# A change to a kernel

A Trainium2 kernel in raw Bass. Each change is traced through the code before it is run; then its result is given, and at the end why.

## The inputs

From the reference program:

~~~python
D_MODEL = 1024
BATCH = 1
SEQ = 4096
DEPTH = 1
DEC_BATCH = 1
DEC_SEQ = 32
PAST_LEN = 4096
CHUNK = 64
D_MIX = D_MODEL
D_A = D_MIX // 2
D_B = D_MIX - D_A
CONV_A = 3
CONV_B = 31
RMS_EPS = 1e-6
LN_EPS = 1e-5
D_IN = 4 * D_A + 3 * D_B
SPLITS = [D_A, 2 * D_A, 3 * D_A, 4 * D_A, 4 * D_A + D_B, 4 * D_A + 2 * D_B]
kernel_name = "hybrid_shortconv_conformerconv_stream_step"
_drawn_inputs = setup_inputs
def setup_inputs(seed: int = 0) -> dict:
    key = jax.random.key(seed)
    ks = jax.random.split(key, 14)
    f32 = jnp.float32
    return {
        "x_prompt": jax.random.normal(ks[0], (BATCH, SEQ, D_MODEL), f32),
        "x_sample": jax.random.normal(ks[1], (DEC_BATCH, DEC_SEQ, D_MODEL), f32),
        "state_conv_a": jax.random.normal(ks[2], (DEPTH, DEC_BATCH, CONV_A - 1, D_A), f32),
        "state_conv_b": 0.5 * jax.random.normal(ks[3], (DEPTH, DEC_BATCH, CONV_B - 1, D_B), f32),
        "norm_g": 1.0 + 0.02 * jax.random.normal(ks[4], (DEPTH, D_MODEL), f32),
        "w_in": jax.random.normal(ks[5], (DEPTH, D_MODEL, D_IN), f32) * D_MODEL ** -0.5,
        "conv_a_w": jax.random.normal(ks[6], (DEPTH, CONV_A, D_A), f32) * CONV_A ** -0.5,
        "conv_b_w": jax.random.normal(ks[7], (DEPTH, CONV_B, D_B), f32) * CONV_B ** -0.5,
        "conv_b_bias": 0.02 * jax.random.normal(ks[8], (DEPTH, D_B), f32),
        "ln_b_g": 1.0 + 0.02 * jax.random.normal(ks[9], (DEPTH, D_B), f32),
        "ln_b_b": 0.02 * jax.random.normal(ks[10], (DEPTH, D_B), f32),
        "w_out": jax.random.normal(ks[11], (DEPTH, D_MIX, D_MODEL), f32) * D_MIX ** -0.5,
        "final_norm_g": 1.0 + 0.02 * jax.random.normal(ks[12], (D_MODEL,), f32),
    }
def setup_inputs(seed=0):
    import zlib
    import numpy as np
    out = dict(_drawn_inputs(seed))
    spreads = {}
    factors = {'conv_b_bias': 6.37, 'ln_b_g': 8.0, 'ln_b_b': 8.0, 'final_norm_g': 2.888}
    for name, (base, spread) in spreads.items():
        noise = np.random.default_rng([zlib.crc32(name.encode()), seed]).standard_normal(out[name].shape)
        drawn = base * np.exp(spread * noise) if base else spread * noise
        out[name] = __import__('jax').numpy.asarray(drawn.astype(out[name].dtype))
    for name, factor in factors.items():
        out[name] = (out[name] * factor).astype(out[name].dtype)
    return out
~~~

## The kernel

This version passes the check below. Parts that the changes do not touch are left out, as marked.

~~~python
import concourse.bass as bass
from concourse import mybir
from contextlib import ExitStack
F32 = mybir.dt.float32
F32R = mybir.dt.float32r
I32 = mybir.dt.int32
ALU = mybir.AluOpType
ACT = mybir.ActivationFunctionType
P = 128
D = 1024
KC = D // P
DA = 512
JT = DA // P
SEQ, SAMPLE = 4096, 32
KA, KB = 3, 31
HA, HB = KA - 1, KB - 1
RMS_EPS, LN_EPS = 1e-6, 1e-5
RMS_SCALE = D ** -0.5
BLOCKS = 9
TB = 460
PAD = BLOCKS * TB - SEQ - SAMPLE
S0, P0 = PAD, PAD + SAMPLE
TOK = BLOCKS * TB
STAT_COLS = 4
STAT_ROWS = TB // STAT_COLS
HALF = KC // 2
HC = HALF * P
SECTION = {"h": 0, "b": 1, "c": 2, "z": 3, "a": 4, "g": 5, "zb": 6}
ORDER = [("ga", 0), ("zz", 0), ("hc", 0), ("ga", 1), ("bz", 0), ("hc", 1), ("bz", 1),
         ("ga", 2), ("zz", 1), ("hc", 2), ("ga", 3), ("bz", 2), ("hc", 3), ("bz", 3)]
G14 = len(ORDER)
UNITS = 5
PERIODS = UNITS * G14
II, III = G14, 4 * G14
PRODUCTS = 7 * (III - II)
# ... lines 36 to 72 left out
def numbered(ops):
    at, c = {}, 0
# ... lines 75 to 92 left out
VW, UW = 968, 928
VP, UP = HB + SAMPLE + HB, HA + SAMPLE + HA
BLK0 = TB - P0
# ... lines 96 to 108 left out
    before, after, end = {}, {}, {}
    for n in range(PERIODS):
        quota = tap_quota(n)
        before[n], after[n] = [], []
# ... lines 113 to 125 left out
OB = 512
# ... lines 127 to 132 left out
FIRST_BANK = [7, 6]
HI_ORDER = [0, 1, 3, 2, 4, 5, 6]
def build_program(nc, A):
    ctx = ExitStack()
    with ctx:
        def sb(name, shape, dt=F32, scope=ctx):
            return scope.enter_context(nc.sbuf_tensor(name, shape, dt))
# ... lines 140 to 143 left out
        def sem(name):
            return ctx.enter_context(nc.semaphore(name))
        conv_d = nc.dram_tensor("conv_spill", [DA, TOK], F32).ap()
# ... lines 147 to 149 left out
        forms_d = nc.dram_tensor("weight_forms", [G14, P, 8 * 2 * HC], F32).ap()
        ident = sb("ident", [P, P])
        mean_w, mean_w_f32 = sb_two("mean_w", [P, P])
        gain = sb("gain", [P, KC])
        wb = sb("conv_b_taps", [P, JT, KB])
        bias_b = sb("conv_b_bias_sb", [P, JT])
        wa = sb("conv_a_taps", [P, JT, KA])
        hist_b = sb("hist_b", [P, JT, HB])
        hist_a = sb("hist_a", [P, JT, HA])
        v_carry = sb("v_carry", [P, JT, HB])
        u_carry = sb("u_carry", [P, JT, HA])
        ln_g = sb("ln_g", [P, JT])
# ... lines 162 to 167 stand in the diff
        ssq = sb("row_mean_sq", [P, 2])
        mean_sq = sb("row_mean_sq_eps", [P, 2])
        rstd = sb("rstd", [P, 2])
        early = ExitStack()
        v = sb("v", [P, 2, VW], F32, early)
        acc = sb("conv_b_out", [P, 944], F32, early)
        sets = sb("sets", [P, 2, 4, TB], F32, early)
        ca = sb("conv_a_acc", [P, 2 * TB], F32, early)
# ... lines 176 to 178 left out
        xf, xf_f32 = sb_two("xf", [P, 7, 2 * HALF, TB], early)
        st = sb("x_raw", [P, 4, HALF, TB], F32, early)
        ring, ring_f32 = sb_two("w_ring", [P, 9, 2, HC], early)
# ... lines 182 to 192 left out
        cb1 = sb("conv_b_1", [P, JT, OB])
        hrow = sb("h_rows", [P, 2, D])
        raw = sb("x_rows_again", [P, 2, D])
        cb = [cb0, cb1]
        MIX = [mix1, mix2]
        MIX_F32 = [mix1_f32, mix2_f32]
        ps = ctx.enter_context(nc.psum_tensor("ps", [P, 8, 512], F32))
# ... lines 200 to 207 stand in the diff
            flat = xf_flat_f32 if f32 else xf_flat
            return flat[:, 2 * HC * a:2 * HC * b].rearrange("p (c l m) -> p c l m", c=b - a, l=2)
        def raw_weights(g, f):
            if g == 1:
                return ring_f32[:, 8, :, :] if f == 0 else row[:, :].rearrange("p (c m) -> p c m", c=2)
            at = (8 + f) * 2 * HC
            return xf_flat_f32[:, at:at + 2 * HC].rearrange("p (c m) -> p c m", c=2)
# ... lines 215 to 229 left out
        def out_pair(s):
            return ps[:, 2 * s:2 * s + 2, :].rearrange("p b t -> p (b t)")
        def slot_of(q):
            return (q + 4) % 9
# ... lines 234 to 249 stand in the diff
        x01_lo = sem("x01_lo")
        st_in = [sem(f"x_raw_in_{x}") for x in range(4)]
        rows_in = sem("x_row_in")
        row_sq = sem("x_row_squared")
        x_ms = sem("x_mean_square_eps")
# ... lines 255 to 261 left out
        xf_lo = sem("x_form_lo")
        x8_hi = sem("x8_hi")
# ... lines 264 to 270 stand in the diff
        ring_in = [sem(f"w_ring_in_{s}") for s in range(9)]
        tile_done = sem("tile_done")
        product_done = sem("product_done")
        half_done = sem("half_tile_done")
# ... lines 275 to 432 left out
        def _(sp):
            chan = lambda t: t.rearrange("(j p) k -> p j k", p=P)
            consts = [(wb[:, :, :], chan(A["conv_b_w"])), (wa[:, :, :], chan(A["conv_a_w"])),
# ... lines 436 to 448 stand in the diff
            def load_row(w, r):
# ... lines 450 to 452 left out
                need(sp, row_sq, 8 * (w - 1) + r)
                src = prompt_rows(2 * w + r // STAT_COLS)[:, r % STAT_COLS, :]
                sp.dma_start(row[0:STAT_ROWS, :], src).then_inc(rows_in, 16)
            def load_st(w, x):
                if w == 1:
                    sp.wait_ge(x01_lo, 8)
                else:
                    sp.wait_ge(xf_lo, 7 * (w - 1))
                src = A["xT"][2 * w + x // 2, :, x % 2].rearrange("p (k t) -> p k t", t=TB)
                sp.dma_start(st[:, x, :, :], src).then_inc(st_in[x], 16)
            def send_rstd(w, b):
                sp.wait_ge(x_rstd, stat_count(w, b) + 2)
                at = P * STAT_COLS * (2 * w + b)
                dst = rstd_d[0, at:at + TB].rearrange("(r c) -> r c", c=STAT_COLS)
                sp.dma_start(dst, x_rs[0:STAT_ROWS, STAT_COLS * b:STAT_COLS * (b + 1)]).then_inc(rstd_out, 16)
            def spread_rstd(w, b):
                sp.wait_ge(rstd_out, 16 * stat_count(w, b))
                need(sp, x_scaled, 8 * (stat_count(w, b) - 1))
                at = P * STAT_COLS * (2 * w + b)
# ... lines 472 to 487 left out
            def load_w(g):
# ... lines 489 to 492 left out
                for f in range(2):
                    src = A["w_in"][weight_tiles(g)[f]].rearrange("p (c m) -> p c m", c=2)
                    sp.dma_start(raw_weights(g, f), src).then_inc(w_in[f][g % 2], 16)
            def store_forms(g):
                dst = forms_d[g].rearrange("p (c l m) -> p c l m", c=8, l=2)
                sp.wait_ge(w_lo_w, 2 * g + 2)
                sp.dma_start(dst[:, 0:4], chunks(g, 0, 4).bitcast(F32)).then_inc(forms_out[0][g % 2], 16)
                sp.wait_ge(w_lo_s, 2 * g + 2)
                sp.dma_start(dst[:, 4:8], chunks(g, 4, 8).bitcast(F32)).then_inc(forms_out[1][g % 2], 16)
            def load_ring(g, c, slot):
                src = forms_d[g].rearrange("p (c l m) -> p c l m", c=8, l=2)
                sp.dma_start(ring[:, slot, :, :].bitcast(F32), src[:, c]).then_inc(ring_in[slot], 16)
            def load_form(q):
                g, i = q // 7 % G14, q % 7
                if q == 0:
                    for h in range(2):
                        for s in range(2):
                            sp.wait_ge(forms_out[h][s], 16 * 7)
                if 5 <= q < 9:
                    sp.wait_ge(tile_done, 4 * II)
                if q >= 9:
# ... lines 514 to 523 stand in the diff
                blocks = 1 if uu == 4 else 2
                cols = slice(2 * TB * uu, 2 * TB * uu + blocks * TB)
                if kind(n) == "bz":
                    sp.wait_ge(dve_made, DVE_AT[n, "z"])
                    sp.dma_start(outa_d[P * q:P * (q + 1), cols].rearrange("p (b t) -> p b t", t=TB),
                                 sets[:, s, QA:QA + blocks, :]).then_inc(spill_ab[s], 16)
                if kind(n) == "zz":
                    sp.wait_ge(act_made, ACT_AT[n, "A" if uu == 4 else "B"])
                    sp.dma_start(zb_d[2 * P * q:2 * P * q + P, cols].rearrange("p (b t) -> p b t", t=TB),
                                 sets[:, s, QA:QA + blocks, :]).then_inc(spill_ab[s], 16)
                    sp.wait_ge(act_made, ACT_AT[n, "D" if uu == 4 else "C"])
                    sp.dma_start(zb_d[2 * P * q + P:2 * P * (q + 1), cols].rearrange("p (b t) -> p b t", t=TB),
                                 sets[:, s, QD:QD + blocks, :]).then_inc(spill_dc[s], 16)
                if uu in (0, 4) and kind(n) in ("ga", "hc"):
                    stream = "sample" if uu == 0 else "prompt"
                    rows = slice(P * q, P * (q + 1))
                    if kind(n) == "ga":
                        job, at = JT * uu + q, SAMPLE if uu == 0 else TB
# ... lines 542 to 544 left out
                    else:
                        at = SAMPLE if uu == 0 else TB
                        sp.wait_ge(dve_made, DVE_AT[n, "u1s" if uu == 0 else "u1"])
                        sp.dma_start(A[f"new_a_{stream}"][rows, :], u[:, at:at + HA]).then_inc(u_state, 16)
            def store_conv(job):
# ... lines 550 to 555 left out
                else:
                    at = 2 * TB * uu
# ... lines 558 to 562 left out
            def load_wo(e):
                if e == 0:
                    sp.wait_ge(product_done, PRODUCTS)
                need(sp, wo_hi, e - 1)
                sp.dma_start(wo_f32[:, e, 1, :], A["w_out"][P * e:P * (e + 1), :]).then_inc(wo_in[e % 2], 16)
            def load_first(dst, dram, L, j, arrived):
                src = dram[P * j:P * (j + 1), ln_cols(L):ln_cols(L) + OB]
                sp.dma_start(dst[:, j, :], src).then_inc(arrived, 16)
            def first_loads(g, half):
# ... lines 572 to 577 left out
                if g == 4 and half == 0:
                    for s in range(2):
                        sp.wait_ge(spill_ab[s], ab_sent(2 * G14 + s))
                        sp.wait_ge(spill_dc[s], dc_sent(2 * G14 + s))
                if g in (4, 5):
# ... lines 583 to 588 stand in the diff
                sp.wait_ge(ln, ln_event(L - 2, LN_OPS))
                w = ln_width(L)
                src = conv_d.rearrange("(j p) t -> p j t", p=P)[:, :, bass.ds(ln_cols(L), w)]
                sp.dma_start(cb[s][:, :, 0:w], src).then_inc(cb_in[s], 16)
            def load_mix(L, s):
                if not isinstance(L, int) or L >= 2:
                    sp.wait_ge(out_done, RT * (L - 1))
                w = ln_width(L)
# ... lines 597 to 611 stand in the diff
            load_w(2)
            for dst, src in consts:
                sp.dma_start(dst, src).then_inc(const_in, 16)
# ... lines 615 to 628 left out
            for n in range(II, III):
                if n == II:
                    for q in range(5, 9):
                        load_form(q)
                for i in range(7):
                    if i == 0:
                        prepare_x(n, True)
                    if i == 1:
                        store_convs(n)
# ... lines 638 to 647 stand in the diff
                    load_wo(g)
                for c in range(4):
                    if c == 1:
# ... lines 651 to 658 stand in the diff
                if isinstance(R, int) and R == SAMPLE_ROWS:
                    return A[f"{name}_sample"]
                return A[f"{name}_prompt"][bass.ds(P * R, P), :]
            def load_residual(R, s, rows):
                need(sp, h_done, R - 1)
                src = rows_of(R, "x")
                sp.dma_start(raw[0:rows, s, :], src).then_inc(res_in[s], 16)
            def store_y(R, s, rows):
                sp.wait_ge(y_done, R + 1)
                sp.dma_start(rows_of(R, "y"), hrow[0:rows, s, :]).then_inc(y_out[s], 16)
# ... lines 669 to 678 left out
            sp.wait_ge(half_done, 4 * G14)
# ... lines 680 to 682 left out
            sp.dma_start(fgain[:, :], A["final_norm_g"].to_broadcast([P, D])).then_inc(fg_in, 16)
# ... lines 684 to 692 left out
            run_steps(sp, step)
            sp.wait_ge(y_out[0], 16 * (SEQ // P // 2 + 1))
# ... lines 695 to 705 stand in the diff
                pool.wait_ge(h_sumsq, count)
                pool.tensor_tensor(mean_sq[0:rows, r:r + 1], ssq[0:rows, r:r + 1], eps[0:rows, :],
                                   ALU.add).then_inc(h_ms, 1)
                pool.wait_ge(h_ms, count)
                pool.tensor_tensor(rstd[0:rows, r:r + 1], mean_sq[0:rows, r:r + 1],
# ... lines 711 to 723 stand in the diff
                part = st[:, e // HALF, e % HALF, :]
                pool.tensor_tensor(part, part, spread[:, 0:TB], ALU.mult).then_inc(x_scaled, 1)
            def prepare_x(n):
                w, g = unit(n) + 1, n % G14
                if w > 4:
# ... lines 729 to 735 stand in the diff
                    for x in range(e, e + 4):
                        x_scale(w, x)
# ... lines 738 to 744 stand in the diff
                w11, w12, w21, w22 = [raw_chunk(g, c) for c in range(4)]
                pool.tensor_tensor(low(4), w21, w22, ALU.add).then_inc(w_sum, 1)
# ... lines 747 to 749 left out
                pool.wait_ge(w_sum, 4 * g + 3)
                pool.tensor_tensor(low(7), w12, low(5), ALU.subtract).then_inc(w_sum, 1)
# ... lines 752 to 758 stand in the diff
                                       ALU.subtract).then_inc(w_lo_s, 1)
            def edges(n):
                uu, q = unit(n), which(n)
                job = JT * uu + q
                if kind(n) == "ga":
                    wait_v_free(pool, job)
                    to = v[:, job % 2, 0:HB]
                    if uu == 0:
                        pool.wait_ge(const_in, 112)
                        pool.tensor_copy(to, hist_b[:, q, :]).then_inc(pool_made, 1)
                        pool.memset(v[:, job % 2, HB + SAMPLE:VP], 0.0).then_inc(pool_made, 1)
                    else:
                        pool.wait_ge(pool_made, POOL_AT[n - G14, "carry"])
                        pool.tensor_copy(to, v_carry[:, q, :]).then_inc(pool_made, 1)
                if kind(n) == "hc":
                    wait_u_free(pool, n)
                    if uu == 0:
                        pool.tensor_copy(u[:, 0:HA], hist_a[:, q, :]).then_inc(pool_made, 1)
                        pool.memset(u[:, HA + SAMPLE:UP], 0.0).then_inc(pool_made, 1)
# ... lines 778 to 797 left out
            def carry(n):
# ... lines 799 to 802 left out
                if kind(n) == "ga":
                    at = VW - HB if uu == 0 else 2 * TB
                    pool.tensor_copy(v_carry[:, q, :], v[:, q % 2, at:at + HB]).then_inc(pool_made, 1)
                else:
                    at = UP + BLK0 + TB - HA if uu == 0 else 2 * TB
# ... lines 808 to 814 left out
            def sums(L, s):
# ... lines 816 to 819 left out
                pool.tensor_tensor(ta[:, :, 0:w], cb[s][:, 0:2, 0:w], cb[s][:, 2:4, 0:w],
                                   ALU.add).then_inc(ln_sum, 1)
                pool.wait_ge(ln_sum, 2 * L + 1)
                pool.tensor_tensor(ta[:, 0, 0:w], ta[:, 0, 0:w], ta[:, 1, 0:w], ALU.add).then_inc(ln_sum, 1)
# ... lines 824 to 832 left out
                                   MIX[s][:, 1, 0:JT, 0:w].bitcast(F32), ALU.subtract).then_inc(a_lo, 1)
            def out_weight_low(e):
# ... lines 835 to 846 stand in the diff
                edges(n - 1)
# ... lines 848 to 852 left out
            for n in range(II, III):
# ... lines 854 to 876 left out
            def step(L, s):
                for r, (R, rs, rows) in enumerate(row_tiles(L)):
                    row_rstd(rs, rows, R + 1)
# ... lines 880 to 883 left out
                        sum_low(L + 2)
# ... lines 885 to 895 stand in the diff
                act.activation(row[0:STAT_ROWS, :], row[0:STAT_ROWS, :], ACT.Square, scale=RMS_SCALE,
                               accum_out=x_sq_sum[0:STAT_ROWS, r:r + 1]).then_inc(row_sq, 1)
            def times_gain(w, e):
                x = e // HALF
                k = e % KC
                act.wait_ge(st_in[x], 16 * (w + 1))
                part = st[:, x, e % HALF, :]
                act.activation(part, part, ACT.Copy, scale=gain[:, k:k + 1]).then_inc(x_gain, 1)
# ... lines 904 to 912 left out
            def weight_high(g, p):
                if p < 2:
                    wait_chunks_free(act, g)
                    act.wait_ge(w_in[p][g % 2], 16 * (g // 2 + 1))
                    of = raw_weights(g, p)
# ... lines 918 to 928 stand in the diff
                x_slot_free(act, w, i)
                src = {P1: (x_scaled, 16 * (w - 1) + 4, 0), P2: (x_scaled, 16 * (w - 1) + 8, 1),
                       P3: (x_scaled, 16 * w, 3), P5: (xf_sum, 4 * w - 3, None), P7: (xf_sum, 4 * w - 2, 2),
                       P6: (xf_sum, 4 * w - 1, 0), P4: (xf_sum, 4 * w, 1)}[i]
                act.wait_ge(src[0], src[1])
                for h in range(2):
                    k = slice(2 * h, 2 * h + 2)
                    of = xf_f32[:, i, HALF + 2 * h:HALF + 2 * h + 2, :] if src[2] is None else st[:, src[2], k, :]
                    act.activation(xf[:, i, k, :], of, ACT.Copy).then_inc(xf_hi, 1)
            def x8_high(r):
                act.wait_ge(x_scaled, 48 + 4 * (r // 2) + 4)
                act.wait_ge(product_done, product(III - 1, P1))
                act.activation(xf[:, 0, 2 * r:2 * r + 2, :], st[:, r // 2, 2 * (r % 2):2 * (r % 2) + 2, :],
                               ACT.Copy).then_inc(x8_hi, 1)
            FUNC = {"ga": ACT.Sigmoid, "zz": ACT.Silu, "hc": ACT.Copy, "bz": ACT.Silu}
            def evacuate(n, t):
                if t % 2 and kind(n) != "zz":
                    return
                wait_tile(act, n, t)
                (wait_a_free, wait_d_free, wait_b_free, wait_c_free)[t](act, n)
                act.activation(sets[:, n % 2, QUARTER[TILE_QUARTER[t]], :], ps[:, bank_of(n, t), 0:TB],
                               FUNC[kind(n)]).then_inc(act_made, 1)
            def copy(n, i, quarter, copied):
                bank = set_banks(n)[0 if i == P5 else 2]
                act.wait_ge(product_done, product(n, i))
                act.activation(sets[:, n % 2, quarter, :], ps[:, bank, 0:TB], ACT.Copy).then_inc(copied, 1)
            def gate_in_place(n):
# ... lines 956 to 958 left out
                for x, name in enumerate(act_ops(n)):
# ... lines 960 to 963 left out
                    else:
                        act.wait_ge(c22_made, n - II + 1)
                        src = ps[:, set_banks(n)[2], 0:TB] if name == "D" else q
                        if name == "D":
                            act.wait_ge(product_done, product(n, P4))
                        act.activation(q, src, FUNC[kind(n)]).then_inc(act_made, 1)
            def out_weight_high(e):
                act.wait_ge(wo_in[e % 2], 16 * (e // 2 + 1))
                act.activation(wo[:, e, 0, :], wo_f32[:, e, 1, :], ACT.Copy).then_inc(wo_hi, 1)
# ... lines 973 to 978 stand in the diff
                w = ln_width(L)
                act.wait_ge(ln, ln_event(L, 1))
                act.activation(tb[:, :, 0:w], cb[s][:, 0:2, 0:w], ACT.Square).then_inc(ln_sq, 1)
                act.wait_ge(ln_mean, L + 1)
                act.activation(ta[:, :, 0:w], cb[s][:, 2:4, 0:w], ACT.Square).then_inc(ln_sq, 1)
            def sum_high(L):
                w = ln_width(L)
                act.wait_ge(ln_sum, 2 * L + 2)
                act.activation(ta_split[:, 1, 0:w], ta[:, 0, 0:w], ACT.Copy).then_inc(ln_sum_hi, 1)
            def var_high(L):
                w = ln_width(L)
                act.wait_ge(ln, ln_event(L, 3))
                act.activation(tb_split[:, 1, 0:w], tb[:, 0, 0:w], ACT.Copy).then_inc(ln_var_hi, 1)
            def silus(L, s):
                w = ln_width(L)
                act.wait_ge(ln, ln_event(L, 16))
                for j in range(JT):
                    act.activation(cb[s][:, j, 0:w], cb[s][:, j, 0:w], ACT.Silu, scale=ln_g[:, j:j + 1],
                                   bias=ln_b[:, j:j + 1]).then_inc(ln_silu, 1)
            def mixed_b_high(L, s):
# ... lines 999 to 1020 stand in the diff
            weight_high(1, 3)
            evacuate(0, 2)
            for n in range(1, II):
                last_unit = n == II - 1
                if n == 1:
                    evacuate(n, 0)
                    evacuate(n, 1)
# ... lines 1028 to 1100 left out
            def row_square_out(R, s, rows):
                act.wait_ge(h_done, R + 1)
                act.activation(out_pair(2)[0:rows, :], hrow[0:rows, s, :], ACT.Square, scale=RMS_SCALE,
                               accum_out=ssq[0:rows, s:s + 1]).then_inc(h_sumsq, 1)
# ... lines 1105 to 1112 left out
                    if more(L, 2) and r == 1:
                        sum_high(L + 2)
# ... lines 1115 to 1120 stand in the diff
                for k in range(KC):
                    if k % HALF == 0:
                        dve.wait_ge(st_in[2 * b + k // HALF], 16)
                    part = st[:, 2 * b + k // HALF, k % HALF, :]
                    dve.scalar_tensor_tensor(part, part, gain[:, k:k + 1], ps[:, FIRST_BANK[b], 0:TB],
                                             ALU.mult, ALU.mult).then_inc(x01_scaled, 1)
            def first_x_low(b):
                for r in range(4):
                    dve.wait_ge(x01_hi, 4 * b + r + 1)
                    dve.tensor_tensor(standing_x(b, 1, 2 * r, 2 * r + 2),
                                      st[:, 2 * b + r // 2, 2 * (r % 2):2 * (r % 2) + 2, :],
                                      standing_x(b, 0, 2 * r, 2 * r + 2).bitcast(F32),
# ... lines 1133 to 1139 stand in the diff
            def form_sum(w, step):
                if step == 0:
                    x_slot_free(dve, w, P5)
                    dve.wait_ge(x_scaled, 16 * w)
                    dve.tensor_tensor(xf_f32[:, P5, HALF:, :], st[:, 2, :, :], st[:, 0, :, :],
# ... lines 1145 to 1150 left out
                elif step == 2:
                    dve.wait_ge(xf_lo, 7 * (w - 1) + P1 + 1)
                    dve.tensor_tensor(st[:, 0, :, :], st[:, 2, :, :], st[:, 0, :, :], ALU.add).then_inc(xf_sum, 1)
# ... lines 1154 to 1157 left out
            def form_low(w, i):
                dve.wait_ge(xf_hi, 14 * (w - 1) + 2 * HI_ORDER.index(i) + 2)
                src = {P1: 0, P2: 1, P3: 3, P7: 2, P6: 0, P4: 1}.get(i)
                of = xf_f32[:, P5, HALF:, :] if i == P5 else st[:, src, :, :]
# ... lines 1162 to 1192 left out
                first_tile_made(n, "A")
# ... lines 1194 to 1318 left out
            def b_low(L, s):
                w = ln_width(L)
                dve.wait_ge(b_hi, L + 1)
# ... lines 1322 to 1334 stand in the diff
                taps(TAPS_BEFORE[n])
                if n + 1 < II:
                    weights_low(n + 1)
# ... lines 1338 to 1430 left out
        def _(pe):
            def split_product(out, terms, start=True, stop=True, goes_on=False):
                mm = None
                for x, (ahi, alo, bhi, blo) in enumerate(terms):
                    pe.matmul(out, ahi, bhi, start=(start and x == 0), stop=False, skip_group_check=goes_on)
                    pe.matmul(out, ahi, blo, start=False, stop=False, skip_group_check=goes_on)
# ... lines 1437 to 1442 stand in the diff
                for c in range(STAT_COLS):
                    col = STAT_COLS * b + c
                    mm = pe.matmul(to[:, c, :], x_rs[0:STAT_ROWS, col:col + 1].to_broadcast([STAT_ROWS, P]),
                                   ident[0:STAT_ROWS, 0:STAT_ROWS], start=True, stop=True)
                mm.then_inc(first_spread, 1)
            def weight_cols(chunk, k):
                cols = slice(P * k, P * (k + 1))
                return chunk[:, 0, cols], chunk[:, 1, cols]
            def standing_tile(n, t):
# ... lines 1452 to 1456 left out
                for r in range(4):
                    if n == 0 and f == 0:
                        pe.wait_ge(x01_lo, 4 * b + r + 1)
# ... lines 1460 to 1463 left out
                    mm = split_product(ps[:, bank_of(n, t), 0:TB], terms, r == 0, r == 3)
# ... lines 1465 to 1500 left out
            def late_tile(n, t):
# ... lines 1502 to 1510 left out
                elif g == 2:
                    wait_evacuated(pe, III - 1, 1)
                else:
                    wait_evacuated(pe, n - 3, t)
                for h in range(2):
# ... lines 1516 to 1518 left out
                    pe.wait_ge(ring_in[late_slot(r)], late_weights_in(r))
                    terms = [(*weight_cols(ring[:, late_slot(r), :, :], k), xf[:, 0, HALF * h + k, :],
                              xf[:, 1, HALF * h + k, :]) for k in range(HALF)]
                    split_product(ps[:, bank_of(n, t), 0:TB], terms, h == 0, h == 1).then_inc(half_done, 1)
            def channel_mean(L, split, done):
                w, dst = ln_width(L), ps[:, STAT_BANK, :]
# ... lines 1525 to 1527 left out
                pe.wait_ge(ln_sum_lo, L + 1)
                channel_mean(L, ta_split, ln_mean)
# ... lines 1530 to 1540 stand in the diff
                    strassen_product(n, i)
            for n in range(III, PERIODS):
                if n == III + 5:
# ... lines 1544 to 1546 left out
                if n == III + 8:
# ... lines 1548 to 1550 left out
            def rows_out(L, s, r, R, rs):
# ... lines 1552 to 1555 left out
                for half_d in range(2):
                    cols = slice(512 * half_d, 512 * half_d + 512)
# ... lines 1558 to 1561 left out
                    mm = split_product(ps[:, 2 * rs + half_d, :], terms)
# ... lines 1563 to 1575 left out
def kernel(**inputs):
# ... lines 1577 to 1585 left out
    rows = _np.concatenate([sample[:PAD], sample, g["x_prompt"][0]])
# ... lines 1587 to 1593 left out
        "norm_g": by_tile(g["norm_g"][0]),
# ... lines 1595 to 1609 left out
    A, feed = {}, {}
    for name, a in arrays.items():
        feed[f"in_{name}"] = a
        A[name] = nc.dram_tensor(f"in_{name}", a.shape, _mybir.dt.from_np(a.dtype), kind="ExternalInput").ap()
    for name, shape in outs.items():
        A[name] = nc.dram_tensor(f"out_{name}", shape, F32, kind="ExternalOutput").ap()
# ... lines 1616 to 1620 left out
~~~

## The check

Each version is built for the chip and then run in the instruction-level simulator with its race detector on. The run must end, and the outputs must be finite and agree with the reference within bounds. A version can fail by a data race, a semaphore race, a deadlock, NaN or inf, wrong values, a read of memory that it has not written, or a refusal by the build. The simulator fills memory that was never written with NaN and refuses most reads of bytes that still belong to an earlier tile. The race detector takes semaphore waits and drains, with what follows from them, as order. Queue order serves between TensorE's matmuls and transposes, except in the row-tile case below; on another engine it does not order a compute instruction's write after an earlier compute instruction's read, whatever the distance. It also counts as data races, when nothing orders them, two engines on one PSUM bank and 32-partition quadrant, reads included; two matmuls from different row tiles of one tiling mode into one bank and quadrant; and two Pool instructions in which different Q7 cores both read or both write the same 16 partitions, the cores being counted from each operand's start partition. A wait on an engine's compute instruction covers its earlier compute instructions. Most reads of SBUF or PSUM bytes last written under another tensor's name are refused, padding included.

## Change 1, to the kernel above

~~~diff
--- before.py
+++ after.py
@@ -162,6 +162,7 @@
         ln_b = sb("ln_b", [P, JT])
         minus_half = sb("minus_half", [P, 1])
         eps = sb("rms_eps", [P, 1])
+        ones = sb("ones", [P, 1])
         x_sq_sum = sb("x_mean_square", [P, 2 * STAT_COLS])
         x_var = sb("x_mean_square_eps", [P, 2 * STAT_COLS])
         x_rs = sb("x_rstd_columns", [P, 2 * STAT_COLS])
@@ -200,8 +201,11 @@
         acc_ps = ps[:, ACC_BANK:ACC_BANK + 2, :].rearrange("p b t -> p (b t)")
         xf_flat = xf[:, :, :, :].rearrange("p s k t -> p (s k t)")
         xf_flat_f32 = xf_f32[:, :, :, :].rearrange("p s k t -> p (s k t)")
-        first_rows = [xf_flat_f32[:, 5 * 2 * HALF * TB:5 * 2 * HALF * TB + 4 * D].rearrange("p (c d) -> p c d", c=4),
-                      ring_f32[:, 4:8, :, :].rearrange("p c l m -> p c (l m)")]
+        first_squares = [xf_f32[:, 6, :, :],
+                         ring_f32[:, 4:8, :, :].rearrange("p c l m -> p (c l m)")[:, 0:2 * HALF * TB]
+                         .rearrange("p (k t) -> p k t", t=TB)]
+        def first_stats(b):
+            return ps[0:STAT_ROWS, FIRST_BANK[b], 0:STAT_COLS]
         def chunks(g, a, b, f32=False):
             if g % 2:
                 return (ring_f32 if f32 else ring)[:, a:b, :, :]
@@ -234,16 +238,24 @@
         def weights_in(q):
             return 16 * (q // 9 + 1)
         def late_slot(r):
-            return 5 + r % 4
+            return slot_of(PRODUCTS + r) if r < 28 else 5 + r % 4
         def late_weights_in(r):
-            return 16 * (33 + r // 4 + 1)
+            slot = late_slot(r)
+            return 16 * (len([q for q in range(PRODUCTS) if slot_of(q) == slot])
+                         + len([x for x in range(r + 1) if late_slot(x) == slot]))
+        def late_after(p):
+            if p < 19:
+                return p + 9
+            if 22 <= p < 26:
+                return p + 6
+            return p + 4 if 28 <= p < 4 * G14 - 4 else None
         const_in = sem("const_in")
         gain_in = sem("norm_g_in")
         ready0 = sem("pool_consts_ready")
         mean_w_ready = sem("mean_weights_ready")
-        rows0_in = [sem(f"first_rows_in_{h}") for h in range(2)]
-        rows1_in = sem("second_rows_in")
-        first_sq = sem("first_rows_squared")
+        first_sq = sem("first_blocks_squared")
+        first_sum = sem("first_squares_summed")
+        first_stat = sem("first_mean_squares")
         first_spread = sem("first_rstd_spread")
         x01_scaled = sem("x01_scaled")
         x01_hi = sem("x01_hi")
@@ -264,7 +276,8 @@
         x8_lo = sem("x8_lo")
         w_in = [[sem(f"w_raw_in_{f}_{s}") for s in range(2)] for f in range(2)]
         w_sum = sem("w_sums")
-        w_hi = sem("w_hi")
+        w_hi_w = sem("w_hi_of_weights")
+        w_hi_s = sem("w_hi_of_sums")
         w_lo_w = sem("w_lo_of_weights")
         w_lo_s = sem("w_lo_of_sums")
         forms_out = [[sem(f"w_forms_out_{h}_{s}") for s in range(2)] for h in range(2)]
@@ -436,13 +449,6 @@
                       (hist_b[:, :, :], chan(A["state_conv_b"])), (hist_a[:, :, :], chan(A["state_conv_a"])),
                       (bias_b[:, :], A["conv_b_bias"]),
                       (ln_g[:, :], A["ln_b_g"]), (ln_b[:, :], A["ln_b_b"])]
-            def load_first_rows(h):
-                for at, src, a, count in ((0, "x_sample", 0, PAD), (PAD, "x_sample", 0, SAMPLE),
-                                          (P0, "x_prompt", 0, BLK0)):
-                    src = A[src][a:a + count, :].rearrange("(r c) d -> r c d", c=STAT_COLS)
-                    r = at // STAT_COLS
-                    sp.dma_start(first_rows[0][r:r + count // STAT_COLS, 2 * h:2 * h + 2, :],
-                                 src[:, 2 * h:2 * h + 2, :]).then_inc(rows0_in[h], 16)
             def prompt_rows(b):
                 at = BLK0 + TB * (b - 1)
                 return A["x_prompt"][at:at + TB, :].rearrange("(r c) d -> r c d", c=STAT_COLS)
@@ -514,10 +520,10 @@
                     sp.wait_ge(product_done, q - 8)
                 load_ring(g, CHUNK_OF[i], slot_of(q))
             def load_late(r):
-                if r < 4:
-                    sp.wait_ge(product_done, PRODUCTS - 4 + r)
+                if r < 9:
+                    sp.wait_ge(product_done, PRODUCTS + r - 8)
                 else:
-                    sp.wait_ge(half_done, r - 3)
+                    sp.wait_ge(half_done, r - 8 if r < 28 else (r - 5 if r < 32 else r - 3))
                 load_ring(r // 4, r % 4, late_slot(r))
             def spill(n):
                 uu, q, s = unit(n), which(n), n % 2
@@ -583,6 +589,8 @@
                     load_first(mix1_f32[:, 0, 0:JT, :], outa_d, 0, j, first_oa)
                 if g in (6, 7):
                     load_first(mix1_f32[:, 0, JT:, :], zb_d, 0, j, first_zt)
+                if g == 8 and half == 0:
+                    sp.wait_ge(half_done, 22)
                 if g in (8, 9):
                     load_first(cb1, conv_d, 1, j, first_cb[1])
             def load_cb(L, s):
@@ -597,15 +605,12 @@
                 for at, dram, arrived in ((0, outa_d, oa_in), (JT, zb_d, zt_in)):
                     src = dram.rearrange("(j p) t -> p j t", p=P)[:, :, bass.ds(ln_cols(L), w)]
                     sp.dma_start(MIX_F32[s][:, 0, at:at + JT, 0:w], src).then_inc(arrived[s], 16)
-            load_first_rows(0)
-            load_first_rows(1)
-            sp.dma_start(gain[:, :], A["norm_g"]).then_inc(gain_in, 16)
             for x in range(2):
                 src = A["xT"][0, :, x].rearrange("p (k t) -> p k t", t=TB)
                 sp.dma_start(st[:, x, :, :], src).then_inc(st_in[x], 16)
+            sp.dma_start(gain[:, :], A["norm_g"]).then_inc(gain_in, 16)
             load_w(0)
             load_w(1)
-            sp.dma_start(first_rows[1][0:STAT_ROWS, :, :], prompt_rows(1)).then_inc(rows1_in, 16)
             for x in range(2, 4):
                 src = A["xT"][1, :, x % 2].rearrange("p (k t) -> p k t", t=TB)
                 sp.dma_start(st[:, x, :, :], src).then_inc(st_in[x], 16)
@@ -638,10 +643,11 @@
                     if i == 4:
                         spill(n - 1)
                         prepare_x(n, False)
-                    if 7 * (n - II) + i + 9 < PRODUCTS:
-                        load_form(7 * (n - II) + i + 9)
-                    if n == III - 1 and 2 <= i <= 5:
-                        load_late(i - 2)
+                    q = 7 * (n - II) + i + 9
+                    if q < PRODUCTS:
+                        load_form(q)
+                    else:
+                        load_late(q - PRODUCTS)
             for n in range(III, PERIODS):
                 g = n - III
                 if g < KC:
@@ -651,8 +657,8 @@
                         store_convs(n)
                     if c == 2:
                         spill(n - 1)
-                    if 4 * g + c + 4 < 4 * G14:
-                        load_late(4 * g + c + 4)
+                    if late_after(4 * g + c) is not None:
+                        load_late(late_after(4 * g + c))
                     if c in (0, 2):
                         first_loads(g, c // 2)
             def rows_of(R, name):
@@ -695,11 +701,12 @@
             sp.wait_ge(y_out[1], 16 * (SEQ // P // 2))
         @block.gpsimd
         def _(pool):
+            pool.memset(ones[:, :], 1.0).then_inc(ready0, 1)
             pool.memset(eps[:, :], RMS_EPS).then_inc(ready0, 1)
             pool.memset(minus_half[:, :], -0.5).then_inc(ready0, 1)
             pool.memset(mean_w_f32[:, :], 1.0 / DA).then_inc(ready0, 1)
             pool.memset(ident[:, :], 0.0).then_inc(ready0, 1)
-            pool.wait_ge(ready0, 4)
+            pool.wait_ge(ready0, 5)
             pool.affine_select(out=ident[:, :], in_=ident[:, :], compare_op=ALU.not_equal, fill=1.0,
                                base=0, pattern=[[-1, P]], channel_multiplier=1).then_inc(ready0, 1)
             def row_rstd(r, rows, count):
@@ -711,13 +718,16 @@
                                    minus_half[0:rows, :], ALU.pow).then_inc(h_rstd, 1)
             def x_row_rstd(b, count):
                 cols = slice(STAT_COLS * b, STAT_COLS * (b + 1))
-                pool.tensor_tensor(x_var[0:STAT_ROWS, cols], x_sq_sum[0:STAT_ROWS, cols],
-                                   eps[0:STAT_ROWS, :].to_broadcast([STAT_ROWS, STAT_COLS]), ALU.add).then_inc(x_ms, 1)
                 pool.wait_ge(x_ms, count)
                 need(pool, rstd_out, 16 * (count - 4))
                 pool.tensor_tensor(x_rs[0:STAT_ROWS, cols], x_var[0:STAT_ROWS, cols],
                                    minus_half[0:STAT_ROWS, :].to_broadcast([STAT_ROWS, STAT_COLS]),
                                    ALU.pow).then_inc(x_rstd, 1)
+            def x_mean_square(w, b):
+                cols = slice(STAT_COLS * b, STAT_COLS * (b + 1))
+                pool.wait_ge(row_sq, 8 * (w - 1) + STAT_COLS * (b + 1))
+                pool.tensor_tensor(x_var[0:STAT_ROWS, cols], x_sq_sum[0:STAT_ROWS, cols],
+                                   eps[0:STAT_ROWS, :].to_broadcast([STAT_ROWS, STAT_COLS]), ALU.add).then_inc(x_ms, 1)
             def x_scale(w, e):
                 pool.wait_ge(x_gain, 16 * (w - 1) + e + 1)
                 pool.wait_ge(x_spread, 16 * stat_count(w, e // KC))
@@ -729,7 +739,7 @@
                     return
                 if g == 5 or (g == 9 and w < 4):
                     b = (g - 5) // 4
-                    pool.wait_ge(row_sq, 8 * (w - 1) + STAT_COLS * (b + 1))
+                    x_mean_square(w, b)
                     x_row_rstd(b, stat_count(w, b) + 2)
                 if g in (6, 7) or (g in (10, 11) and w < 4):
                     e = {6: 0, 7: 4, 10: 8, 11: 12}[g]
@@ -738,7 +748,7 @@
             def weight_sums(g):
                 wait_chunks_free(pool, g)
                 if g == 1:
-                    pool.wait_ge(first_sq, 8)
+                    pool.wait_ge(first_stat, 2)
                 for f in range(2):
                     pool.wait_ge(w_in[f][g % 2], 16 * (g // 2 + 1))
                 low = lambda c: chunks(g, c, c + 1, True)[:, 0, 1, :]
@@ -752,7 +762,7 @@
             def sums_low(g):
                 pool.wait_ge(w_sum, 4 * g + 4)
                 for h in range(2):
-                    pool.wait_ge(w_hi, 4 * g + 3 + h)
+                    pool.wait_ge(w_hi_s, 2 * g + h + 1)
                     pool.tensor_tensor(chunks(g, 4 + 2 * h, 6 + 2 * h)[:, :, 1, :],
                                        chunks(g, 4 + 2 * h, 6 + 2 * h, True)[:, :, 1, :],
                                        chunks(g, 4 + 2 * h, 6 + 2 * h)[:, :, 0, :].bitcast(F32),
@@ -835,12 +845,11 @@
                 pool.wait_ge(wo_hi, e + 1)
                 pool.tensor_tensor(wo[:, e, 1, :], wo_f32[:, e, 1, :], wo[:, e, 0, :].bitcast(F32),
                                    ALU.subtract).then_inc(wo_lo, 1)
-            pool.wait_ge(first_sq, 4)
             x_row_rstd(0, 1)
+            pool.wait_ge(x01_lo, 4)
             weight_sums(0)
+            x_row_rstd(1, 2)
             sums_low(0)
-            pool.wait_ge(first_sq, 8)
-            x_row_rstd(1, 2)
             weight_sums(1)
             sums_low(1)
             for n in range(1, II):
@@ -885,11 +894,14 @@
             run_steps(pool, step)
         @block.scalar
         def _(act):
-            def first_square(b, c):
-                rows = first_rows[b][0:STAT_ROWS, c, :]
-                act.activation(rows, rows, ACT.Square, scale=RMS_SCALE,
-                               accum_out=x_sq_sum[0:STAT_ROWS, STAT_COLS * b + c:STAT_COLS * b + c + 1]
-                               ).then_inc(first_sq, 1)
+            def first_square(b, h):
+                act.wait_ge(st_in[2 * b + h], 16)
+                act.activation(first_squares[b][:, HALF * h:HALF * (h + 1), :], st[:, 2 * b + h, :, :], ACT.Square,
+                               scale=RMS_SCALE).then_inc(first_sq, 1)
+            def first_mean_square(b):
+                act.wait_ge(first_stat, b + 1)
+                act.activation(x_var[0:STAT_ROWS, STAT_COLS * b:STAT_COLS * (b + 1)], first_stats(b), ACT.Identity,
+                               bias=eps[0:STAT_ROWS, :]).then_inc(x_ms, 1)
             def row_square(w, r):
                 act.wait_ge(rows_in, 16 * (8 * (w - 1) + r + 1))
                 act.wait_ge(x_ms, 2 * (w - 1) + r // STAT_COLS + 1)
@@ -918,11 +930,10 @@
                 else:
                     act.wait_ge(w_sum, 4 * g + 2 * p - 2)
                     of = chunks(g, 2 * p, 2 * p + 2, True)[:, :, 1, :]
-                act.activation(chunks(g, 2 * p, 2 * p + 2)[:, :, 0, :], of, ACT.Copy).then_inc(w_hi, 1)
+                act.activation(chunks(g, 2 * p, 2 * p + 2)[:, :, 0, :], of, ACT.Copy).then_inc(
+                    w_hi_w if p < 2 else w_hi_s, 1)
             def first_x_high(b, r):
                 act.wait_ge(x01_scaled, KC * b + 2 * r + 2)
-                if b:
-                    act.wait_ge(first_sq, 4)
                 act.activation(standing_x(b, 0, 2 * r, 2 * r + 2), st[:, 2 * b + r // 2, 2 * (r % 2):2 * (r % 2) + 2, :],
                                ACT.Copy).then_inc(x01_hi, 1)
             def form_high(w, i):
@@ -973,6 +984,8 @@
             def mixed_a_high(L, s):
                 w = ln_width(L)
                 wait_mix(act, first_oa, oa_in, L, s)
+                if isinstance(L, int) and L == 0:
+                    act.wait_ge(half_done, 28)
                 act.activation(MIX[s][:, 1, 0:JT, 0:w], MIX_F32[s][:, 0, 0:JT, 0:w],
                                ACT.Copy).then_inc(a_hi, 1)
             def squares(L, s):
@@ -999,22 +1012,22 @@
                 w = ln_width(L)
                 act.wait_ge(ln, ln_event(L, 17))
                 act.activation(MIX[s][:, 1, JT:, 0:w], cb[s][:, :, 0:w], ACT.Copy).then_inc(b_hi, 1)
-            for c in range(STAT_COLS):
-                if c % 2 == 0:
-                    act.wait_ge(rows0_in[c // 2], 48)
-                first_square(0, c)
+            first_square(0, 0)
+            first_square(0, 1)
             weight_high(0, 0)
             weight_high(0, 1)
+            act.wait_ge(ready0, 6)
+            first_mean_square(0)
             for r in range(4):
                 first_x_high(0, r)
+            weight_high(1, 0)
+            weight_high(1, 1)
+            first_square(1, 0)
+            first_square(1, 1)
+            evacuate(0, 0)
+            first_mean_square(1)
             weight_high(0, 2)
             weight_high(0, 3)
-            weight_high(1, 0)
-            weight_high(1, 1)
-            act.wait_ge(rows1_in, 16)
-            for c in range(STAT_COLS):
-                first_square(1, c)
-            evacuate(0, 0)
             for r in range(4):
                 first_x_high(1, r)
             weight_high(1, 2)
@@ -1115,6 +1128,16 @@
             run_steps(act, step)
         @block.vector
         def _(dve):
+            def first_sums(b):
+                sq = first_squares[b]
+                for h in range(2):
+                    dve.wait_ge(first_sq, 2 * b + h + 1)
+                    a = HALF * h
+                    dve.tensor_tensor(sq[:, a:a + 2], sq[:, a:a + 2], sq[:, a + 2:a + 4], ALU.add).then_inc(first_sum, 1)
+                dve.wait_ge(first_sum, 4 * b + 2)
+                dve.tensor_tensor(sq[:, 0:2], sq[:, 0:2], sq[:, HALF:HALF + 2], ALU.add).then_inc(first_sum, 1)
+                dve.wait_ge(first_sum, 4 * b + 3)
+                dve.tensor_tensor(sq[:, 0:1], sq[:, 0:1], sq[:, 1:2], ALU.add).then_inc(first_sum, 1)
             def first_x_scale(b):
                 dve.wait_ge(gain_in, 16)
                 dve.wait_ge(first_spread, b + 1)
@@ -1133,7 +1156,7 @@
                                       ALU.subtract).then_inc(x01_lo, 1)
             def weights_low(g):
                 for f in range(2):
-                    dve.wait_ge(w_hi, 4 * g + f + 1)
+                    dve.wait_ge(w_hi_w, 2 * g + f + 1)
                     dve.tensor_tensor(chunks(g, 2 * f, 2 * f + 2)[:, :, 1, :], raw_weights(g, f),
                                       chunks(g, 2 * f, 2 * f + 2)[:, :, 0, :].bitcast(F32),
                                       ALU.subtract).then_inc(w_lo_w, 1)
@@ -1322,13 +1345,15 @@
                 chained(L, 18, lambda: dve.tensor_tensor(MIX[s][:, 0, JT:, 0:w], cb[s][:, :, 0:w],
                                                          MIX[s][:, 1, JT:, 0:w].bitcast(F32), ALU.subtract))
             first_ln = {5: centre, 6: square_sums, 7: var_low, 8: normalise, 10: gate, 12: b_low}
+            first_sums(0)
+            weights_low(0)
             first_x_scale(0)
-            weights_low(0)
             first_x_low(0)
             weights_low(1)
+            first_sums(1)
             first_x_scale(1)
             first_x_low(1)
-            dve.wait_ge(ready0, 5)
+            dve.wait_ge(ready0, 6)
             dve.tensor_copy(mean_w[:, :], mean_w_f32[:, :]).then_inc(mean_w_ready, 1)
             dve.wait_ge(const_in, 112)
             for n in range(1, II):
@@ -1437,6 +1462,12 @@
                     mm = pe.matmul(out, alo, bhi, start=False, stop=(stop and x == len(terms) - 1),
                                    skip_group_check=goes_on)
                 return mm
+            def first_statistics(b):
+                pe.wait_ge(first_sum, 4 * b + 4)
+                sq = first_squares[b][:, 0, :].rearrange("p (r c) -> p c r", c=STAT_COLS)
+                for c in range(STAT_COLS):
+                    mm = pe.matmul(first_stats(b)[:, c:c + 1], sq[:, c, :], ones[:, :], start=True, stop=True)
+                mm.then_inc(first_stat, 1)
             def first_rstd(b):
                 pe.wait_ge(x_rstd, b + 1)
                 to = ps[:, FIRST_BANK[b], 0:TB].rearrange("p (r c) -> p c r", c=STAT_COLS)
@@ -1530,11 +1561,14 @@
             def var(L):
                 pe.wait_ge(ln, ln_event(L, 4))
                 channel_mean(L, tb_split, ln_var)
-            pe.wait_ge(ready0, 5)
+            pe.wait_ge(ready0, 6)
+            first_statistics(0)
             first_rstd(0)
             for n, t in TILE_AT:
                 standing_tile(n, t)
                 if (n, t) == (0, 1):
+                    first_statistics(1)
+                if (n, t) == (1, 0):
                     first_rstd(1)
             for n in range(II, III):
                 for i in range(7):
~~~

### Trace

**1. Hunks in order.**
- New `ones` [P,1].
- `first_squares[0]` is xf slot 6; `first_squares[1]` is the first 3680 floats of ring slots 4–7. `first_stats(b)` is columns 0–3 of bank 7 or 6, partitions 0–114.
- `late_slot`, `late_weights_in`, `late_after` and `load_late` use nine ring slots for r < 28.
- Semaphores: `rows0_in` and `rows1_in` are removed, `first_sum` and `first_stat` added, and `w_hi` split into `w_hi_w` and `w_hi_s`.
- SP: row loads removed, gain loaded after xT, new waits for `half_done` 22.
- Pool: `ready0` grows to 6; `x_mean_square` is split out; startup is reordered.
- ACT: `first_square` reads `st`, `first_mean_square` is new, startup is reordered, `mixed_a_high` waits for `half_done` 28.
- DVE: `first_sums` is new, `weights_low(0)` moves up. PE: `first_statistics` is new, and `first_rstd(1)` moves from after (0,1) to after (1,0).

**2. Are the new statistics right and legal?** `Square` with scale 1/32 gives x²/1024 from `st`. `first_sums` folds eight k-planes: 0:2 += 2:4, 4:6 += 6:8, wait 4b+2, 0:2 += 4:6, wait 4b+3, 0 += 1. That makes four increments per block, and PE waits for 4b+4. The stationary operand `sq[:, c, :]` is [128,115] with step 4, `ones` is [128,1], and the output is [115,1] fp32, so the contraction sums 128 partitions. Each `start=True` clears bits of bank × quadrants but not data, by the Trainium skill's PSUM page, so columns written earlier survive. `Identity` with `eps` as bias then yields the mean plus eps in `x_var`. Values agree with the removed row path.

**3. Who writes the new operands first?** `ready0` has five memsets (`ones`, `eps`, `minus_half`, `mean_w`, `ident`) and `affine_select`: six. Pool waits for 5 before the select; PE, ACT and DVE wait for 6. `st` is covered by `st_in[2*b + h]` at 16. `x_var` is read by Pool after `x_ms`. Every byte of the 3680-float views that `first_sums` reads is written by the two `first_square` calls under the same f32 name.

**4. Do the scratch bytes collide?** Weights of g = 0 use xf floats 0–8191, and raw weights 8192–10239; slot 6 starts at 22080. The definition of `standing_x` is left out. If block 1 lies on slot 6, its first write follows `x01_scaled` of block 1, which needs `first_spread` 2, a PE matmul after `first_statistics(0)`. Block 0's first write needs `first_spread` 1, also after it. So the removed `first_sq` wait is not missed. In the ring, `weight_high(1,0)` and `(1,1)` write chunks 0–3; raw uses slot 8 and `row`. Pool's sums into 4–7 wait for `first_stat` 2, after PE's last read.

**5. In-place scaling of st.** DVE multiplies `st` after ACT squares it. `first_sums(0)` waits for `first_sq` 2 and `first_sums(1)` for 4, both earlier on DVE than the matching `first_x_scale`, so the write follows the read by a semaphore.

**6. PSUM banks 7 and 6.** ACT reads `first_stats(b)`, increments `x_ms`, Pool increments `x_rstd`, and PE waits for `x_rstd` b+1 before overwriting the bank in `first_rstd`. DVE reads only after `first_spread`. During (1,0), bank 6 may be read by ACT; formerly it was live there too, read by DVE. `bank_of` is left out, but if (1,0) used bank 6 the earlier order would have destroyed the spread rstd.

**7. x_ms with two incrementers.** ACT gives 1 and 2. Pool gives 3 only after `x_row_rstd(1, 2)` waited for 2, so no wait can be met by the wrong one. Pool's rewrite of `x_var` in `x_mean_square(1,0)` follows `row_sq` 4 from ACT. ACT's row squares follow `first_x_high`, hence `x01_scaled`, `first_spread` and `x_rstd`: the read by `pow` is ordered without leaning on the Pool queue.

**8. Startup cycle?** ACT squares block 0; DVE sums; PE statistics 0; ACT mean, `x_ms` 1; Pool `x_rstd` 1; PE spread; DVE scale; ACT high; DVE low, `x01_lo` 4. Pool then does `weight_sums(0)`, which needs raw weights only. ACT goes through `weight_high(1,0)`, `(1,1)`, `first_square(1,*)`, `evacuate(0,0)`; DVE does `weights_low(1)`, `first_sums(1)`. PE after (0,1) finds `first_sum` 8, ACT then gives `x_ms` 2, and Pool, out of `weight_sums(0)`, gives `x_rstd` 2. `weight_high(0,2)` needs `w_sum` 2, already done; `sums_low(0)` gets `w_hi_s` 1 and 2. No cycle among these.

**9. Does PE reach (1,0) before it needs block 1?** `TILE_AT` is left out. If (0,2) preceded (1,0), it would wait for `x01_lo` 5 and `first_rstd(1)` would never run. Printed hints favour (1,0) early: ACT makes g = 1's high weights and DVE `weights_low(1)` before block 1, and ACT's loop singles out n = 1 with `evacuate(n, 0)` and `(n, 1)`. This stays open, leaning safe.

**10. Split w_hi counts.** Weights order is (0,0),(0,1),(1,0),(1,1): 2g+f+1. Sums order is (0,2),(0,3),(1,2),(1,3): 2g+h+1. Both match their waits.

**11. Late ring.** PRODUCTS = 294, so r maps to slot (1+r) % 9. r = 0: slot 1, previous q = 285, wait `product_done` 286. r = 8: slot 0, q = 293, wait 294. r = 9: slot 1, previous r = 0, wait `half_done` 1. r = 27: previous 18, wait 19. r = 28: slot 5, previous 22, wait 23. r = 31: slot 8, previous 25, wait 26. r = 32: previous 28, wait 29. Each is the reader's count.
Arrivals: slot 1 has 32 earlier loads, so r = 0 waits for 528; slot 5 has 33, as the old constant. The product phase issues r = 0–8 (q up to 302). `late_after` gives 9–27, 28–31, 32–55: all 56 once, each waiting for p+1 halves, which PE reaches without that load.

**12. Later tensors over ring slots 0–4.** Addresses are in left-out lines. Slots 2–4 are last read at r = 19, 20 and 21, which fits the wait for 22 before `cb1`; slots 0 and 1 end at r = 26 and 27, which fits 28 in `mixed_a_high`. Other late tensors cannot be placed. Can the ACT wait lock? It follows loads at g = 4 and 5, and halves through g = 6 need evacuations no later than g = 3. Its exact place before or after `sum_high` is unseen; PE's mean at III+5 would need `sum_high` first.

**13. Weighing.** No certain fault appears in printed lines. The riskiest new access is the ring load into slots 0–4 during the late tiles, closed by `half_done` 22 and 28 for the tensors that name it. The unseen `TILE_AT` order leaves some chance of deadlock. The forecast is a pass.

Verdict before the run: it passes the check (chance of passing: 75 in 100).

### Result

The version passed the check. It also gave the right result on a Trainium2 chip.

## Why change 1 passed

A near version deadlocked:

~~~text
DeadlockException: Deadlock detected!
simulate(): machine quiescent with 59 timeline(s) still parked — deadlock:
  core 0 I-1465: parked on SemWait { wait: SyncWait { sync_type: semaphore, id: 117, ant_name: Some("x_mean_square_eps"), wait_mode: sem_ge_imm, wait_value: Some(2), wait_reg: None }, receive_overhead_ns: 35 }
  core 0 I-2577: parked on SemWait { wait: SyncWait { sync_type: semaphore, id: 106, ant_name: Some("first_mean_squares"), wait_mode: sem_ge_imm, wait_value: Some(2), wait_reg: None }, receive_overhead_ns: 8 }
[cut]
~~~

From that version to this one:

~~~diff
--- before.py
+++ after.py
@@ -277,5 +277,6 @@
         w_in = [[sem(f"w_raw_in_{f}_{s}") for s in range(2)] for f in range(2)]
         w_sum = sem("w_sums")
-        w_hi = sem("w_hi")
+        w_hi_w = sem("w_hi_of_weights")
+        w_hi_s = sem("w_hi_of_sums")
         w_lo_w = sem("w_lo_of_weights")
         w_lo_s = sem("w_lo_of_sums")
@@ -762,5 +763,5 @@
                 pool.wait_ge(w_sum, 4 * g + 4)
                 for h in range(2):
-                    pool.wait_ge(w_hi, 4 * g + 3 + h)
+                    pool.wait_ge(w_hi_s, 2 * g + h + 1)
                     pool.tensor_tensor(chunks(g, 4 + 2 * h, 6 + 2 * h)[:, :, 1, :],
                                        chunks(g, 4 + 2 * h, 6 + 2 * h, True)[:, :, 1, :],
@@ -930,5 +931,6 @@
                     act.wait_ge(w_sum, 4 * g + 2 * p - 2)
                     of = chunks(g, 2 * p, 2 * p + 2, True)[:, :, 1, :]
-                act.activation(chunks(g, 2 * p, 2 * p + 2)[:, :, 0, :], of, ACT.Copy).then_inc(w_hi, 1)
+                act.activation(chunks(g, 2 * p, 2 * p + 2)[:, :, 0, :], of, ACT.Copy).then_inc(
+                    w_hi_w if p < 2 else w_hi_s, 1)
             def first_x_high(b, r):
                 act.wait_ge(x01_scaled, KC * b + 2 * r + 2)
@@ -1155,5 +1157,5 @@
             def weights_low(g):
                 for f in range(2):
-                    dve.wait_ge(w_hi, 4 * g + f + 1)
+                    dve.wait_ge(w_hi_w, 2 * g + f + 1)
                     dve.tensor_tensor(chunks(g, 2 * f, 2 * f + 2)[:, :, 1, :], raw_weights(g, f),
                                       chunks(g, 2 * f, 2 * f + 2)[:, :, 0, :].bitcast(F32),
~~~

The easiest place to break was the reordered startup. ACT now runs `weight_high(1, 0)` and `weight_high(1, 1)`, then `first_mean_square(1)`, and only afterwards `weight_high(0, 2)`.

`weights_low(1)` waits with `dve.wait_ge(w_hi_w, 2 * g + f + 1)`, that is 3 and 4. Exactly those two ACT copies supply them, before ACT's statistics wait.

In the near version one `w_hi` counted every copy and DVE waited for `4 * g + f + 1`, so 5 first. Four copies come before `first_mean_square(1)`, and the fifth, `weight_high(0, 2)`, comes after it. ACT therefore waits for `first_stat` 2; PE needs `first_sums(1)`; that stands behind `weights_low(1)` on DVE, which needs the fifth copy.

The message shows `first_mean_squares` at 2, likely ACT, and `x_mean_square_eps` at 2, likely Pool in `x_row_rstd(1, 2)`. The DVE wait is not among the printed lines; it follows from the code.

The shared counter had a second fault, not run: waits 3 and 4 of `sums_low(0)` could be met by the g = 1 copies. In the old kernel all four g = 0 copies preceded those of g = 1, which protected the count. The rule comes from the code: a cumulative count stands for particular copies only in issue order.

The trace in hindsight. The forecast was right. Steps 8 and 10 decide it together: step 8 puts ACT's g = 1 weight copies before the second statistics, and step 10 matches the counts ("2g+f+1"), which for g = 1 are 3 and 4.



Step 13 names the ring loads as riskiest; the near run shows that the startup counter was at least as exposed.

Steps 9 and 12 rested on left-out lines: the order of `TILE_AT`, and the addresses of later tensors and ACT's place relative to `sum_high`. The pass settles the deadlock doubts of both, and for the simulated schedule the overlap doubt of step 12; the chip result was also right.

To carry over. When startup work on one engine is reordered, recount every wait on a semaphore shared by several kinds of producer: check which instruction supplies the awaited value and whether it now stands behind a wait that depends on the waiter.
